# A change to a kernel

A Trainium2 kernel in raw Bass. Each change is traced through the code before it is run; then its result is given, and at the end why.

## The inputs

From the reference program:

~~~python
D_MODEL = 2048
BATCH = 1
SEQ = 256
DEPTH = 1
CHUNK = 64
PLE_DIM = 256
DN_HEADS = 16
DN_HEAD_DIM = 128
DN_WIDTH = DN_HEADS * DN_HEAD_DIM
SHORT_CONV = 4
CONV_CH = D_MODEL
CONV_KERNEL = 31
N_BRANCHES = 2
EPS = 1e-6
IN_SIZES = (3 * DN_WIDTH,
            DN_WIDTH,
            DN_HEADS,
            DN_HEADS,
            2 * CONV_CH,
            CONV_CH,
            N_BRANCHES * D_MODEL)
IN_COLS = sum(IN_SIZES)
N_HEADS = 16
QK_NOPE_DIM = 128
ROPE_DIM = 64
V_HEAD_DIM = 128
Q_LORA_RANK = 512
KV_LORA_RANK = 512
MLA_WIDTH = N_HEADS * V_HEAD_DIM
CONV_WIDTH = D_MODEL
CONV_K = 3
ROPE_THETA = 10000.0
RMS_EPS = 1e-6
BLOCK_Q = 128
IN_SPLIT = [
    Q_LORA_RANK,
    KV_LORA_RANK,
    ROPE_DIM,
    MLA_WIDTH,
    CONV_WIDTH,
    CONV_WIDTH,
    CONV_WIDTH,
    CONV_WIDTH,
    D_MODEL,
    D_MODEL,
]
IN_TOTAL = sum(IN_SPLIT)
_drawn_inputs = setup_inputs
def setup_inputs(seed=0):
    out = dict(first_inputs(seed))
    for name, value in second_inputs(seed + 1).items():
        if name != "x":
            out[name + "_2"] = value
    return out
def setup_inputs(seed=0):
    import zlib
    import numpy as np
    out = dict(_drawn_inputs(seed))
    spreads = {}
    factors = {'b_gate': 8.0,
     'b_dw': 2.892,
     'ln_b': 6.536,
     'pre_norm_g_2': 2.822,
     'q_a_norm_g_2': 8.0,
     'kv_a_norm_g_2': 8.0,
     'post_norm_g_2': 5.432}
    for name, (base, spread) in spreads.items():
        noise = np.random.default_rng([zlib.crc32(name.encode()), seed]).standard_normal(out[name].shape)
        drawn = base * np.exp(spread * noise) if base else spread * noise
        out[name] = __import__('jax').numpy.asarray(drawn.astype(out[name].dtype))
    for name, factor in factors.items():
        out[name] = (out[name] * factor).astype(out[name].dtype)
    return out
~~~

## The kernel

This version passes the check below. Parts that the changes do not touch are left out, as marked.

~~~python
from contextlib import ExitStack
import concourse.bass as bass
from concourse import mybir
ALU = mybir.AluOpType
ACT = mybir.ActivationFunctionType
AX = mybir.AxisListType
F32 = mybir.dt.float32
F32R = mybir.dt.float32r
I32 = mybir.dt.int32
P = 128
TOK = 256
TT = TOK // P
D = 2048
KT = D // P
NB = 512
NJ = D // NB
CT = NB // P
CHUNK_KT = 4
CHUNK = CHUNK_KT * NB
HALF = CHUNK // 2
RAW = 4
HL = 4
LEAD = 3
LO_CREDIT = 2 * RAW
EPS = 1e-6
ROW_BYTES = 512
OWN_BYTES = 49 * 1024
HEADS, DK = 16, 128
SEQ_CHUNK = 64
# ... lines 30 to 35 stand in the diff
CHUNK_ROWS = [slice(c * SEQ_CHUNK, (c + 1) * SEQ_CHUNK) for c in range(TOK // 2 // SEQ_CHUNK)]
EARLY, LATE = slice(0, SEQ_CHUNK // 2), slice(SEQ_CHUNK // 2, SEQ_CHUNK)
BLK = SEQ_CHUNK // 2
BLOCKS = [slice(b * BLK, (b + 1) * BLK) for b in range(P // BLK)]
TURN = 32
TURN_LANDED = 16 * (P // TURN)
TURNS_YA = NJ
TURNS_FC = TURNS_YA + NJ - 1
TURNS_YC = TURNS_FC + 2 * NJ
MTR_YA, MTR_ATTN, MTR_Y = 0, 1, 1 + NJ
PRAW_LANDED = 3 * 16 * (P // TURN)
SHORT = 4
PLE = 256
C_QKV = 0
C_Z = 3 * D
C_BA = C_Z + D
C_GLU = C_BA + 2 * HEADS
C_ZB = C_GLU + 2 * D
C_GATE = C_ZB + D
LORA = 512
NOPE, ROPE, VD = 128, 64, 128
QH = NOPE + ROPE
KVH = NOPE + VD
TAPS2 = 3
SCORES = 3 * P
C2_QA = 0
C2_KV = LORA
C2_KR = 2 * LORA
C2_ZM = C2_KR + ROPE
C2_CIN = C2_ZM + D
C2_BG = C2_CIN + D
C2_CG = C2_BG + D
C2_ZC = C2_CG + D
C2_GM = C2_ZC + D
C2_GC = C2_GM + D
ROPE_THETA = 10000.0
TWO_PI = 6.283185307179586
TWO_PI_1, TWO_PI_2, TWO_PI_3 = 6.28125, 0.001934051513671875, 1.255665914356996e-06
PI_BELOW = 3.1415925
ATT_SCALE = (NOPE + ROPE) ** -0.5
R_DW, R_BDW, R_LNG, R_LNB, R_GPRE, R_GPRE2, R_CW2, R_SC = 0, 31, 32, 33, 34, 35, 36, 40
N_ROWS = R_SC + 3 * SHORT
SQ_X, SQ_LN, SQ_MIX, SQ_PLE, SQ_PLE1, SQ_X2, SQ_OUT, SQ_OUT1 = range(1, 9)
RSTD_X, RSTD_LN, RSTD_MIX, RSTD_PLE, RSTD_PLE1, RSTD_X2, RSTD_QA, RSTD_KV, RSTD_OUT, RSTD_OUT1 = range(1, 11)
OP_HT, OP_X1, OP_H2, OP_LAT = 0, NJ, 2 * NJ, 3 * NJ
OP_M, OP_ATTN, OP_Y = 0, NJ, 2 * NJ
ROWS_X = TT
ROWS_PLE = ROWS_X + TT * NJ
TANH_ZB, TANH_Z, TANH_PLE, TANH_ZC, TANH_ZM = 0, NJ, 2 * NJ, 3 * NJ, 4 * NJ
ONCE_TAPS, ONCE_RDIAG, ONCE_P_LO, ONCE_KR, ONCE_KR_SCALED, ONCE_KRT = range(1, 7)
LANDED_P, LANDED_X2_OUT, LANDED_X2 = 16, 32, 48
TILE0_DONE, TILE0_TR = range(1, 3)
TILE0_TANH, TILE0_HI = 1, 1
TILE0_GATED, TILE0_READY, TILE0_LO = 1, 2, 2
MASK_IDENT, MASK_TRI, MASK_LVL, MASK_CAUSAL = range(1, 5)
PREP_GPRE, PREP_NARROW, PREP_BA, PREP_PC, PREP_GLOG, PREP_KEND, PREP_ANGLE = range(1, 8)
# ... lines 92 to 154 left out
class Chain:
    def __init__(self, eng, sem):
        self.eng, self.sem, self.n = eng, sem, 0
    def inc(self, ins):
        ins.then_inc(self.sem, 1)
        self.n += 1
    def wait(self, lag=0):
        if self.n > lag:
            self.eng.wait_ge(self.sem, self.n - lag)
    def link(self, ins):
        self.inc(ins)
        self.wait()
    def step(self):
        self.eng.sem_inc(self.sem, 1)
        self.n += 1
        self.wait()
    def restart(self):
        if self.n:
            self.step()
            self.eng.sem_clear(self.sem)
        self.n = 0
def build_layer(nc, t, out):
# ... lines 177 to 179 left out
    def sem(name):
        if name not in sems:
            sems[name] = ctx.enter_context(nc.semaphore(name))
        return sems[name]
# ... lines 184 to 186 left out
        return nc.dram_tensor(name, shape, dt, kind="Internal").ap()
    def kp(w):
        return w.rearrange("(kt p) n -> p kt n", p=P)
    w_in, w_in2 = kp(t["w_in"][0]), kp(t["w_in_2"])
    w_br_a, w_br_b, w_out = kp(t["w_br_a"][0]), kp(t["w_br_b"][0]), kp(t["w_out"][0])
    w_ple_gate, w_ple_proj = kp(t["w_ple_gate"][0]), kp(t["w_ple_proj"][0])
    w_q_b, w_kv_b = kp(t["w_q_b_2"]), kp(t["w_kv_b_2"])
    w_o_mla, w_o_conv, w_out2 = kp(t["w_o_mla_2"]), kp(t["w_o_conv_2"]), kp(t["w_out_2"])
    tok = lambda a: a.rearrange("(t p) n -> p t n", p=P)
    gate_dram = dram("gate_spill", (2, NJ, P, TT * NB))
    uT_dram = dram("conv_branch_spill", (2, NJ, P, CT * TOK), F32R)
    oT_dram = dram("delta_branch_spill", (2, NJ, P, CT * TOK), F32R)
    cT_dram = dram("short_conv_spill", (2, NJ, P, CT * TOK), F32R)
    o_dram = dram("attention_spill", (NJ, P, TT * NB))
    egc_dram = dram("decay_spill", (TT, HEADS, P))
    praw_dram = dram("projection_spill", (3, TOK, NB))
    turn_dram = dram("turn_spill", (TOK, NB))
    p_dram = dram("softmax_spill", (P, GH * SCORES))
    x2_dram = dram("residual_spill", (TOK, D))
    with ctx:
        ident = sb("ident", [P, P])
        tri_incl = sb("tri_incl", [P, P])
        strict_lo = sb("strict_lo", [P, P])
        same = sb("same", [P, P])
        half_ones = sb("half_ones", [P, 2, P])
        lvl = sb("lvl", [P, LEVELS - 1, BLK])
        ident_b = sb("ident_b", [P, BLK])
        own_half = sb("own_half", [P, 2])
        m1u = sb("m1u", [P, SEQ_CHUNK])
        tri_c, ident_c = sb("tri_c", [P, SEQ_CHUNK]), sb("ident_c", [P, SEQ_CHUNK])
        ones_mean = sb("ones_mean", [P, P])
        pc = sb("pc", [P, KT, N_ROWS])
        pc2 = sb("pc2", [P, N_ROWS2])
        lnh = sb("lnh", [P, KT, 2])
        neg_half = sb("neg_half", [P, 1])
        beta = sb("beta", [P, TT, HEADS])
        qbeta = sb("qbeta", [P, TT, HEADS])
        glog = sb("glog", [P, TT, HEADS])
        egc = sb("egc", [P, TT, HEADS])
        egcT = sb("egcT", [P, TT * HEADS])
        kend = sb("kend", [P, TT, HEADS])
        egl = sb("egl", [P, TT, 2, HEADS])
        cos_t, sin_t = sb("cos_t", [P, TT, ROPE // 2]), sb("sin_t", [P, TT, ROPE // 2])
        stat = sb("stat", [P, 64])
        def to_row(name):
            gap = -nc.sbuf_base % ROW_BYTES
            if gap:
                sb(name, [P, gap // 4])
        to_row("pad_small")
        raw = sb("raw", [P, RAW, CHUNK])
        w_hi = sb("w_hi", [P, HL, HALF], F32R)
        w_lo = sb("w_lo", [P, HL, HALF], F32R)
        r1h, r1l = sb("r1h", [P, KT, TOK], F32R), sb("r1l", [P, KT, TOK], F32R)
        arena_at = nc.sbuf_base
        assert arena_at % ROW_BYTES == 0 and OWN_BYTES % ROW_BYTES == 0
        with ExitStack() as st:
# ... lines 243 to 248 stand in the diff
            bgt = s1("bgt", [P, 2, NB])
            th0 = s1("th0", [P, TT, NB])
            sz0 = s1("sz0", [P, TT, NB])
            narrow_t = sz0[:, 0, 0:TOK]
            lvl_wide = th0[:].rearrange("p t n -> p (t n)")[:, 0:(LEVELS - 1) * P].rearrange("p (l n) -> p l n", l=LEVELS - 1)
            m1u_wide = th0[:].rearrange("p t n -> p (t n)")[:, (LEVELS - 1) * P:LEVELS * P]
            pcw = s1("pcw", [P, CT, TAPS + 1])
            bat = s1("bat", [P, TT, 2 * HEADS])
            ba_tmp = s1("ba_tmp", [P, 6, TT, HEADS])
            ba_const = s1("ba_const", [P, 2, HEADS])
            rope_f = s1("rope_f", [P, 6, TT, ROPE // 2])
            pos_i = s1("pos_i", [P, TT], I32)
            pos_f = s1("pos_f", [P, TT])
            inv_f = s1("inv_f", [P, ROPE // 2])
            own_end = delta_at = arena_at + OWN_BYTES
            s1("pad_to_delta", [P, (own_end - nc.sbuf_base) // 4])
            with ExitStack() as st2:
                xt = sb("xt", [P, TT, D], F32, st2)
                crow = sb("crow", [P, SLOTS, P], F32, st2)
            y = s1("y", [P, KT, TOK])
            szT = s1("szT", [P, KT, TOK])
            lnsq = s1("lnsq", [P, CT, TOK])
            lnt = s1("lnt", [P, CT, TOK])
            luh, lul = s1("luh", [P, CT, TOK], F32R), s1("lul", [P, CT, TOK], F32R)
            var = s1("var", [P, TT])
            rows = s1("rows", [P, TOK])
            rdiag = s1("rdiag", [P, TT, P])
        with ExitStack() as st:
            s1 = lambda n, shape, dt=F32: sb(n, shape, dt, st)
            praw = s1("praw", [P, TT, NB])
            cpad = s1("cpad", [P, GH, SHORT - 1 + TOK])
            cy = s1("cy", [P, GH, TOK])
            cth = s1("cth", [P, TT, NB])
            kT, us = s1("kT", [P, GH, TOK]), s1("us", [P, TT, GH, DK])
            ktok, qT = s1("ktok", [P, TT, GH, DK]), s1("qT", [P, GH, TOK])
            kbe, ke = s1("kbe", [P, TT, GH, DK]), s1("ke", [P, TT, GH, DK])
            vb = s1("vb", [P, TT, GH, DK])
            sz = s1("sz", [P, TT, GH, DK])
            wq4 = s1("wq4", [P, 3, GH, SHORT])
            dcol = s1("dcol", [P, 13, TT, GH])
            degl = s1("degl", [P, TT, 2, GH])
            assert nc.sbuf_base <= own_end, (nc.sbuf_base, own_end)
            s1("pad_to_delta2", [P, max(1, (own_end - nc.sbuf_base) // 4)])
            osq, wT = s1("osq", [P, TT, GH, P]), s1("wT", [P, TT, GH, P])
            otok, qdT = s1("otok", [P, TT, GH, P]), s1("qdT", [P, GH, TOK])
            decT, xs, bf, uinv, tinv = [s1(n, [P, TT, GH, SEQ_CHUNK]) for n in ("decT", "xs", "bf", "uinv", "tinv")]
            qkT = s1("qkT", [P, TT, GH, SEQ_CHUNK])
            state = s1("state", [P, GH, DK])
            oh, ol = s1("oh", [P, GH, TOK], F32R), s1("ol", [P, GH, TOK], F32R)
            bdiag = wT[:].rearrange("p t h i -> p (t h i)")[:, 0:TT * GH * SEQ_CHUNK].rearrange("p (m i) -> p m i", i=SEQ_CHUNK)
            gm = xs
            halves_of = lambda tile: [tile[:].rearrange("p t h i -> p (t h i)")[:, n * TT * GH * BLK:(n + 1) * TT * GH * BLK]
                                      .rearrange("p (m i) -> p m i", i=BLK) for n in range(2)]
            (tinv_b, uinv_b), xs_b = halves_of(tinv), halves_of(xs)[0]
            egc_rep = osq[:].rearrange("p t h d -> p (t h d)").rearrange("p (h n) -> p h n", h=GH)
# ... lines 304 to 367 left out
        def _(sp):
# ... lines 369 to 378 left out
            def load_block(ph, bl, w, col, i=0, cl=None):
                cl = 4 * bl if cl is None else cl
                for c in range(KT // CHUNK_KT):
                    load(ph, cl + c, w[:, CHUNK_KT * c:CHUNK_KT * (c + 1), bass.ds(col, NB)], i)
# ... lines 383 to 394 left out
            taps, whole = rows(t["w_dw"][0]), TAPS // ROW_SLOT
            sp.dma_start(crow[:, 0:whole], taps[0:whole * P].rearrange("(s p) c -> p s c", p=P)).then_inc(sem("rows_landed"), 16)
            sp.dma_start(place(whole * ROW_SLOT, TAPS % ROW_SLOT), taps[whole * P:]).then_inc(sem("rows_landed"), 16)
# ... lines 398 to 429 left out
            with sp.Fori(0, NJ) as i:
                ph = PH["FC"]
                load(ph, 0, w_q_b[:, :, bass.ds(i * (GH * QH), NB)], i)
                load(ph, 1, w_q_b[:, :, bass.ds(i * (GH * QH) + (GH * QH - NB), NB)], i)
                load(ph, 2, w_kv_b[:, :, bass.ds(i * (GH * KVH), NB)], i)
                load(ph, 3, w_kv_b[:, :, bass.ds(i * (GH * KVH) + NB, NB)], i)
# ... lines 436 to 454 left out
        def _(pool):
# ... lines 456 to 460 left out
            pool.sem_inc(sem("mask_ready"), 1)
            c.link(g.memset(neg_half[:], -0.5))
            def rsqrt(dst, src, scale, ready, value, post=None, half=None, square=None):
                pool.wait_ge(ready, value)
                n = src.shape[-1]
                c.link(g.tensor_scalar(dst, src, scale, EPS, ALU.mult, ALU.add))
# ... lines 467 to 472 left out
                pool.sem_inc(sem("rstd_ready"), 1)
# ... lines 474 to 490 left out
            c.link(g.memset(half_ones[:], 0.0))
            for n in range(2):
                c.link(g.memset(half_ones[n * SEQ_CHUNK:(n + 1) * SEQ_CHUNK, n, :], 1.0))
            c.link(g.memset(ones_mean[:], 1.0 / D))
            pool.sem_inc(sem("mask_ready"), 1)
            c.link(g.memset(lvl_wide, 0.0))
            c.link(g.memset(m1u_wide, 0.0))
            for l in range(LEVELS - 1):
                s = 4 << l
                v = lvl_wide[:, l, :].rearrange("p (b s) -> p b s", s=s)
                c.link(g.memset(v[:, :, 0:s // 2], 1.0))
                c.link(g.affine_select(out=v, in_=v, compare_op=ALU.is_ge, fill=0.0, base=-s // 2,
                                       pattern=[[-s, P // s], [0, s]], channel_multiplier=1))
                c.link(g.affine_select(out=v, in_=v, compare_op=ALU.is_ge, fill=0.0, base=s - 1,
                                       pattern=[[s, P // s], [0, s]], channel_multiplier=-1))
            v = m1u_wide.rearrange("p (b s) -> p b s", s=2)
            c.link(g.affine_select(out=v[:, :, 1], in_=v[:, :, 1], compare_op=ALU.not_equal, fill=1.0, base=0,
                                   pattern=[[-2, P // 2]], channel_multiplier=1))
            for rows_ in CHUNK_ROWS:
                c.inc(g.tensor_copy(m1u[rows_], m1u_wide[rows_, rows_]))
                c.inc(g.tensor_copy(tri_c[rows_], tri_incl[rows_, rows_]))
                c.inc(g.tensor_copy(ident_c[rows_], ident[rows_, rows_]))
            c.wait()
            c.link(g.memset(own_half[:], 0.0))
            for b, block_rows in enumerate(BLOCKS):
                c.link(g.memset(own_half[block_rows, b % 2:b % 2 + 1], 1.0))
            for b in BLOCKS:
                c.link(g.tensor_copy(lvl[b], lvl_wide[b, :, b]))
                c.link(g.tensor_copy(ident_b[b], ident[b, b]))
            c.wait()
            pool.sem_inc(sem("mask_ready"), 1)
            def read_quarters(land, src, landed):
                for q in range(P // TURN):
                    pool.dma_start(land[q * TURN:(q + 1) * TURN].rearrange("p (m c) -> p m c", c=P),
                                   src[:, q * P:(q + 1) * P].rearrange("(m t) c -> t m c", t=TURN)).then_inc(landed, 16)
            def turn(src, land, n):
                pool.dma_start(tok(turn_dram), src).then_inc(sem("turn_out"), 16)
                pool.wait_ge(sem("turn_out"), 16 * n)
                read_quarters(land, turn_dram, sem("turn_landed"))
            def praw_out(i, n):
                pool.wait_ge(acc_free[n % 2], freed(PH["QKVZ"], n, i))
                c.step()
                pool.dma_start(tok(praw_dram[n]), praw[:]).then_inc(sem("praw_out"), 16)
            def praw_back(i, n):
                pool.wait_ge(sem("praw_out"), i * 48 + 16 * (n + 1) - 48)
                c.step()
                read_quarters(praw[:].rearrange("p t n -> p (t n)"), praw_dram[n], sem("praw_landed"))
            def bias(i):
                pool.dma_start(bgt[:, 0, :], t["b_gate"][0, bass.ds(i * NB, NB)].partition_broadcast(P)).then_inc(sem("bias_landed"), 16)
                pool.dma_start(bgt[:, 1, :], t["b_gate"][0, bass.ds(i * NB + D, NB)].partition_broadcast(P)).then_inc(sem("bias_landed"), 16)
            def gates_out(i):
                for kind, tile in ((0, gtA), (1, gtB)):
                    pool.wait_ge(sem(f"gate{kind}_ready"), i + 1)
                    pool.dma_start(gate_dram[kind, bass.ds(i, 1)].rearrange("a p n -> p (a n)"),
                                   tile[:].rearrange("p t n -> p (t n)")).then_inc(sem("gate_out"), 16)
            bias(0)
# ... lines 547 to 552 stand in the diff
            pool.wait_ge(sem("egc_turned"), 1)
            for a in range(P // 32):
                pool.dma_start(egc_dram.rearrange("t h n -> (t h) n")[:, a * 32:(a + 1) * 32], egcT[a * 32:(a + 1) * 32]).then_inc(sem("egc_out"), 16)
            def turn_gate(j):
                pool.wait_ge(acc_free[j % 2], freed(PH["ZB"], j))
                if j:
                    pool.wait_ge(sem("szT_ready"), j)
                turn(sz0[:], u[:].rearrange("p t n -> p (t n)"), j + 1)
            pool.wait_ge(sem("uT_tr"), NJ)
            for j in range(NJ - 1):
                turn_gate(j)
            rsqrt(var[:], var[:], 1.0 / PARTS, sem("square_ready"), SQ_LN)
            turn_gate(NJ - 1)
            def ln_out(q):
                pool.wait_ge(sem("ln_lo"), q + 1)
                for n, tile in ((0, luh), (1, lul)):
                    pool.dma_start(uT_dram[n, q], tile[:].rearrange("p a b -> p (a b)")).then_inc(sem("uT_out"), 16)
            def inverse_norm(i, dst, src, n):
                pool.wait_ge(sem("qk_square"), i * 2 + (n + 1))
                c.step()
                c.link(g.tensor_scalar(dcol[:, src], dcol[:, src], 0.25, EPS, ALU.mult, ALU.add))
                c.link(g.tensor_tensor(dcol[:, dst], dcol[:, src], neg_half[:, 0:1].to_broadcast([P, TT, GH]), ALU.pow))
            def columns_q(i):
                heads = bass.ds(i * GH, GH)
                inverse_norm(i, 0, 8, 0)
                c.link(g.tensor_scalar(dcol[:, 0], dcol[:, 0], 0.5 * DK ** -0.5, None, ALU.mult))
                c.link(g.tensor_copy(dcol[:, 4], egc[:, :, heads]))
                c.link(g.tensor_copy(dcol[:, 7], glog[:, :, heads]))
                pool.sem_inc(sem("decay_cols"), 1)
            def columns_k(i, first):
                heads = bass.ds(i * GH, GH)
                if not first:
                    pool.wait_ge(sem("scan_ready"), i * SCAN)
                    c.step()
                c.inc(g.tensor_copy(degl[:], egl[:, :, :, heads]))
                c.link(g.tensor_copy(dcol[:, 3], dcol[:, 0]))
                c.link(g.tensor_tensor(dcol[:, 12], dcol[:, 3], dcol[:, 3], ALU.mult))
                inverse_norm(i, 1, 9, 1)
                c.inc(g.tensor_tensor(dcol[:, 6], dcol[:, 9], dcol[:, 1], ALU.mult))
                c.link(g.tensor_tensor(dcol[:, 2], dcol[:, 1], dcol[:, 1], ALU.mult))
                c.link(g.tensor_tensor(dcol[:, 1], dcol[:, 2], qbeta[:, :, heads], ALU.mult))
                c.link(g.tensor_tensor(dcol[:, 5], dcol[:, 1], kend[:, :, heads], ALU.mult))
                pool.sem_inc(sem("cols_ready"), 1)
            def decay_rows(i):
                heads = bass.ds(i * GH, GH)
                for x in range(TT):
                    pool.dma_start(egc_rep[:, :, x * P:(x + 1) * P], egc_dram[x, heads].partition_broadcast(P)).then_inc(sem("egc_landed"), 16)
            def delta_norm(d):
                pool.wait_ge(sem("o_square"), d + 1)
                c.step()
                c.link(g.tensor_tensor(dcol[:, 10], dcol[:, 11], dcol[:, 12], ALU.mult))
                c.link(g.tensor_scalar(dcol[:, 10], dcol[:, 10], 1.0 / DK, EPS, ALU.mult, ALU.add))
                c.link(g.tensor_tensor(dcol[:, 10], dcol[:, 10], neg_half[:, 0:1].to_broadcast([P, TT, GH]), ALU.pow))
                c.link(g.tensor_tensor(dcol[:, 10], dcol[:, 10], dcol[:, 3], ALU.mult))
                pool.sem_inc(sem("o_rstd"), 1)
            def delta_out(d):
                pool.wait_ge(sem("oT_lo"), 2 * (d + 1))
                for n, tile in ((0, oh), (1, ol)):
                    pool.dma_start(oT_dram[n, bass.ds(d, 1)].rearrange("a p n -> p (a n)"),
# ... lines 612 to 626 left out
            c.restart()
            with pool.Fori(1, NJ - 1) as i:
# ... lines 629 to 639 left out
                c.restart()
# ... lines 641 to 655 left out
            def load_gate(kind, j, n):
                src = gate_dram[kind, bass.ds(j, 1)].rearrange("a p n -> p (a n)")
# ... lines 658 to 703 left out
            pool.sem_inc(sem("mask_ready"), 1)
            rsqrt(stat[:, 48:50], stat[:, 44:46], 1.0 / LORA, acc_free[0], freed(PH["QA"], 0))
            rsqrt(stat[:, 50:52], stat[:, 46:48], 1.0 / LORA, acc_free[1], freed(PH["KVA"], 0))
            pool.sem_inc(sem("ost_free"), 1)
            pool.sem_inc(sem("ct_free"), 1)
            c.restart()
# ... lines 710 to 717 left out
            for i in range(NJ):
                turn_softmax(i)
                pool.wait_ge(sem("ost_ready"), i + 1)
                c.step()
                pool.dma_start(o_dram[bass.ds(i, 1)].rearrange("a p n -> p (a n)"), ost[:].rearrange("p t h d -> p (t h d)")).then_inc(sem("o_out"), 16)
                pool.wait_ge(sem("o_out"), i * 16 + 16)
                pool.sem_inc(sem("ost_free"), 1)
# ... lines 725 to 729 left out
                c.step()
                for n, r in enumerate((r1h, r1l)):
                    pool.dma_start(cT_dram[n, bass.ds(i, 1)].rearrange("a p n -> p (a n)"),
                                   r[:, 2 * CT:3 * CT].rearrange("p a b -> p (a b)")).then_inc(sem("cT_out"), 16)
                pool.wait_ge(sem("cT_out"), i * 32 + 32)
                pool.sem_inc(sem("ct_free"), 1)
                c.restart()
# ... lines 737 to 752 left out
        def _(act):
# ... lines 754 to 788 left out
            def decays_softplus():
# ... lines 790 to 794 left out
                act.sem_inc(sem("table_ready"), 1)
            def decays_exp():
# ... lines 797 to 800 left out
                act.sem_inc(sem("table_ready"), 1)
            def decays_kend():
                act.wait_ge(sem("prep_ready"), PREP_KEND)
                c.link(A(kend[:], kend[:], ACT.Exp))
                act.sem_inc(sem("table_ready"), 1)
            def rope_sines():
# ... lines 807 to 809 left out
                act.sem_inc(sem("table_ready"), 1)
# ... lines 811 to 818 left out
            def upad_copy(i):
                act.wait_ge(sem("uT_tr"), i + 1)
                c.inc(nc.scalar.copy(upad[:, 0:2, TAPS - 1:], X[:, 0].rearrange("p (a b) -> p a b", a=2)))
                c.link(nc.scalar.copy(upad[:, 2:4, TAPS - 1:], X[:, 1].rearrange("p (a b) -> p a b", a=2)))
                const = lambda a, r: pc[:, bass.ds(i * CT + a, 1), r:r + 1].rearrange("p a n -> p (a n)")
                for a in range(CT):
                    ins = A(ycur[:, a], upad[:, a, 0:TOK], ACT.Identity, scale=const(a, R_DW), bias=const(a, R_BDW))
                    if a < CT - 1:
                        c.inc(ins)
                sig(ins, "upad_ready", i + 1)
# ... lines 829 to 851 left out
            c.restart()
            with act.Fori(0, ph.iters) as i:
# ... lines 854 to 865 left out
                c.restart()
# ... lines 867 to 878 left out
            c.restart()
# ... lines 880 to 897 left out
            def own(ph, hl, i, first):
                for n, (evac, _, pad, (_, conv_end), silu, back) in enumerate(OWN_FIRST if first else OWN):
                    if hl == back + 1 and n < 2:
# ... lines 901 to 912 left out
                        c.wait()
# ... lines 914 to 950 left out
            def delta(hl, dv):
# ... lines 952 to 990 left out
                if hl in (18, 20, 22, 24):
# ... lines 992 to 999 left out
                    c.wait()
# ... lines 1001 to 1016 left out
            def ln_value(step):
                q, n = divmod(step, 4)
# ... lines 1019 to 1034 left out
            for hl in range(ph.hn):
# ... lines 1036 to 1055 left out
                for step in range(4 * NJ):
                    if hl == LN_VALUE[step]:
                        ln_value(step)
            z_tanh(ph, 0, True)
            act.wait_ge(sem("uT_out"), 32 * NJ)
            c.restart()
            with act.Fori(1, NJ) as i:
# ... lines 1063 to 1068 left out
                c.restart()
# ... lines 1070 to 1122 left out
            def projected(n):
# ... lines 1124 to 1126 left out
                c.wait()
# ... lines 1128 to 1211 left out
            c.restart()
# ... lines 1213 to 1220 left out
            for i in range(ph.iters):
# ... lines 1222 to 1251 left out
                c.restart()
            ph = PH["FG"]
            for i in range(ph.iters):
                for hl in range(ph.hn):
# ... lines 1256 to 1258 left out
                    if hl == 8:
                        half_tanh(thm[:, :, bass.ds(i * NB, NB)], 0, used(ph, 7, i), half=half_rstd2)
                half_tanh(thc[:, :, bass.ds(i * NB, NB)], 1, used(ph, 15, i), half=half_rstd2)
# ... lines 1262 to 1304 left out
        def _(dve):
# ... lines 1306 to 1335 left out
            def gated(dst, tanh, s, done, free):
                dve.wait_ge(w_used, done)
                for x in range(TT):
                    V.scalar_tensor_tensor(dst(x), tanh(x), 1.0, acc[:, s, x], ALU.add, ALU.mult).then_inc(acc_free[s], 1)
                dve.wait_ge(acc_free[s], free)
            dve.sem_inc(lo_ready, LO_CREDIT)
            c.inc(V.memset(upad[:, :, 0:TAPS - 1], 0.0))
            c.wait()
            dve.sem_inc(sem("conv_done"), 1)
# ... lines 1345 to 1350 left out
            sig(V.tensor_tensor(stat[:, 0:2], stat[:, 40:42], stat[:, 42:44], ALU.add), "square_ready", SQ_X)
            dve.wait_ge(sem("rows_tr"), TR_GAINS)
            c.link(V.tensor_copy(pc[:, :, R_LNG:R_LNG + N_GAINS], X[:, 3, 0:N_GAINS * KT].rearrange("p (r k) -> p k r", k=KT)))
            dve.sem_inc(sem("prep_ready"), 1)
# ... lines 1355 to 1357 left out
            def rope_angles():
# ... lines 1359 to 1363 left out
                c.link(V.tensor_scalar(f(1), f(0), 1.0 / TWO_PI, MAGIC, ALU.mult, ALU.add))
                c.link(V.tensor_scalar(f(1), f(1), -MAGIC, None, ALU.add))
                c.link(V.scalar_tensor_tensor(f(2), f(1), -TWO_PI_1, f(0), ALU.mult, ALU.add))
                c.link(V.scalar_tensor_tensor(f(2), f(1), -TWO_PI_2, f(2), ALU.mult, ALU.add))
                c.link(V.scalar_tensor_tensor(f(2), f(1), -TWO_PI_3, f(2), ALU.mult, ALU.add))
                c.link(V.tensor_scalar(f(2), f(2), PI_BELOW, -PI_BELOW, ALU.min, ALU.max))
                dve.sem_inc(sem("prep_ready"), 1)
            def rope_cosines():
# ... lines 1372 to 1374 left out
                c.link(V.tensor_scalar(ct, ct, -2.0, 1.0, ALU.mult, ALU.add))
            def columns():
# ... lines 1377 to 1380 left out
                c.inc(V.tensor_scalar(pc[:, :, R_DW:R_DW + TAPS], pc[:, :, R_DW:R_DW + TAPS], 0.5, None, ALU.mult))
                c.inc(V.tensor_scalar(lnh[:], pc[:, :, R_LNG:R_LNG + 2], 0.5, None, ALU.mult))
                c.link(V.tensor_scalar(pc2[:, R2_DN:R2_DN + 1], pc2[:, R2_DN:R2_DN + 1], 0.5, None, ALU.mult))
                dve.sem_inc(sem("prep_ready"), 1)
            def stationary_lo(hi, lo, kt, src, gain, ready, value):
                dve.wait_ge(sem(ready), value)
                for a in range(2):
                    ins = V.scalar_tensor_tensor(lo[:, kt + a], src[:, a * TOK:(a + 1) * TOK], gain(kt + a),
                                                 hi[:, kt + a].bitcast(F32), ALU.mult, ALU.subtract)
                    if a == 0:
                        c.inc(ins)
                return ins
            def x_lo(m):
                sig(stationary_lo(r1h, r1l, 2 * m, X[:, m % 4], lambda kt: pc[:, kt, R_GPRE:R_GPRE + 1], "op_hi", 2 * OP_HT + m + 1), "op_lo", 2 * OP_HT + m + 1)
            dve.wait_ge(sem("rstd_ready"), RSTD_X)
            x_scaled(0)
            split(0)
            x_lo(0)
            x_lo(1)
            split(1)
            x_scaled(1)
            split(2)
            def narrow_copy():
                dve.wait_ge(w_used, used(PH["BA"], 0))
                sig(V.tensor_copy(narrow_t[0:2 * HEADS], X[0:2 * HEADS, 3, 0:TOK]), "prep_ready", PREP_NARROW)
            def decays_in():
                dve.wait_ge(sem("rows_tr"), TR_NARROW)
                dve.wait_ge(sem("small_landed"), 64)
                ba = X[:, 3, 0:TT * 2 * HEADS].rearrange("p (t n) -> p t n", t=TT)
                a_in = bat[:, :, HEADS:2 * HEADS]
                c.inc(V.tensor_copy(bat[:, :, 0:HEADS], ba[:, :, 0:HEADS]))
                c.link(V.tensor_tensor(a_in, ba[:, :, HEADS:2 * HEADS], rep(ba_const[:, 1, :], TT), ALU.add))
                c.link(V.tensor_scalar(ba_tmp[:, 1], a_in, -1.0, None, ALU.mult))
                c.inc(V.tensor_tensor(ba_tmp[:, 2], ba_tmp[:, 1], a_in, ALU.min))
                c.link(V.tensor_scalar(ba_tmp[:, 5], a_in, 0.0, None, ALU.max))
                dve.sem_inc(sem("prep_ready"), 1)
            def decays_log():
                dve.wait_ge(sem("table_ready"), TABLE_SOFTPLUS)
                c.link(V.tensor_scalar(beta[:], ba_tmp[:, 0], 0.5, 0.5, ALU.mult, ALU.add))
                c.inc(V.tensor_scalar(qbeta[:], beta[:], 0.25, None, ALU.mult))
                c.link(V.tensor_tensor(ba_tmp[:, 5], ba_tmp[:, 5], ba_tmp[:, 4], ALU.add))
                c.link(V.scalar_tensor_tensor(glog[:], ba_tmp[:, 5], -1.0, rep(ba_const[:, 0, :], TT), ALU.mult, ALU.mult))
                dve.sem_inc(sem("prep_ready"), 1)
            def decays_end():
                dve.wait_ge(sem("table_ready"), TABLE_EXP)
                n16 = TT * HEADS
                kf = kend[:].rearrange("p t h -> p (t h)")
                c.link(V.tensor_copy(kf, X[:, 3, 96:96 + n16]))
                c.link(V.tensor_tensor(kf, kf, X[:, 3, 64:64 + n16], ALU.subtract))
                dve.sem_inc(sem("prep_ready"), 1)
                sig(V.transpose(egcT[:], egc[:].rearrange("p t h -> p (t h)")), "egc_turned", 1)
            def glu(ph, bl, i, sg_free, value):
                dve.wait_ge(acc_free[0], sg_free)
                if value is not None:
                    dve.wait_ge(sem("uT_tr"), value)
                gated(lambda x: u[:, x], lambda x: sg[:, x], 1, used(ph, 8 * bl + 7, i), freed(ph, bl, i))
            def gate_bias(kind, ph, bl, i, value):
                dve.wait_ge(sem("bias_landed"), 32 * value)
                dve.wait_ge(w_used, used(ph, 8 * bl + 7, i))
                for x in range(TT):
                    V.tensor_tensor((gtA, gtB)[kind][:, x], acc[:, kind, x], bgt[:, kind, :], ALU.add).then_inc(acc_free[kind], 1)
            def tap(k, cur, src, w, out):
# ... lines 1443 to 1448 stand in the diff
                    for k, a, i in steps[n * (slot - first) // m:n * (slot - first + 1) // m]:
                        tap(k, ycur[:, a], upad[:, a], pcw[:, a, :], y[:, bass.ds(i * CT + a, 1)].rearrange("p a n -> p (a n)"))
            ph = PH["GLU0"]
            for hl in range(ph.hn):
                if hl + 2 < KT // 2:
                    x_lo(hl + 2)
                if hl in (1, 3):
                    x_scaled(2 + hl // 2)
                ahead(ph, hl)
            ahead(PH["BA"], 0)
            narrow_copy()
            ph = PH["GLU1"]
            for hl in range(ph.hn):
                ahead(ph, hl)
                if hl == 1:
                    decays_in()
                if hl == 2:
                    columns()
                if hl == 3:
                    decays_log()
                if hl == 6:
                    decays_end()
            glu(ph, 0, 0, freed(PH["GLU0"], 0), None)
# ... lines 1472 to 1483 stand in the diff
                        gate_bias(0, ph, 0, i, i + 1)
# ... lines 1485 to 1490 stand in the diff
                c.restart()
            ph = PH["GT3"]
            LAST = NJ - 1
            steps = [(k, a, LAST) for k in range(1, TAPS) for a in range(CT)]
            tap.apart = CT
            for hl in range(ph.hn):
                ahead(ph, hl)
                if hl == 0:
                    c.link(V.tensor_copy(pcw[:], pc[:, LAST * CT:, 0:TAPS + 1]))
                    rope_angles()
                if hl == 3:
                    rope_cosines()
                if hl == 4:
                    dve.wait_ge(sem("upad_ready"), NJ)
                if hl == 8:
                    gate_bias(0, ph, 0, 0, NJ)
                conv_steps(steps, hl, 4, 44)
            gate_bias(1, ph, 1, 0, NJ)
            ph = PH["ZB"]
            def z_gate(j):
                dve.wait_ge(sem("tanh_ready"), TANH_ZB + j + 1)
                gated(lambda x: sz0[:, x], lambda x: th0[:, x], j % 2, used(PH["ZB"], 8 * j + 7), freed(PH["ZB"], j))
            q4 = lambda tile, q: tile[:, CT * q:CT * (q + 1)]
            row4 = rep(rows[:], CT)
            def ln_centered(q):
                dve.wait_ge(sem("rows_ready"), 2)
                V.tensor_tensor(q4(y, q), q4(y, q), row4, ALU.subtract).then_inc(sem("ln_centered"), 1)
            def ln_norm(q):
                dve.wait_ge(sem("rows_ready"), 3)
                dve.wait_ge(sem("ln_centered"), NJ)
                V.tensor_tensor(q4(y, q), q4(y, q), row4, ALU.mult).then_inc(sem("ln_norm"), 1)
            def gate_turned(j):
                sig(turned(szT[:, j * CT:(j + 1) * CT], u[:].rearrange("p t n -> p (t n)"), j + 1), "szT_ready", j + 1)
            for hl in range(ph.hn):
                ahead(ph, hl)
                if at_block(hl, 1) is not None:
                    z_gate(at_block(hl, 1))
                if at_block(hl, 7) is not None:
                    gate_turned(at_block(hl, 7))
                conv_steps(steps, 16 + hl, 4, 44)
                if 16 + hl == 44:
                    c.wait()
                    dve.sem_inc(sem("conv_done"), 1)
                if hl == LN_MEAN + 2:
                    ln_centered(0)
            c.restart()
            ph = PH["QKVZ"]
            def short_conv(hl, n, conv, conv_end, value, tap0):
                if hl == conv:
                    dve.wait_ge(sem("cpad_ready"), value)
                    if tap0:
                        dve.wait_ge(sem("tap0_ready"), n + 1)
                steps, m = [(k, h) for k in range(tap0, SHORT) for h in range(GH)], conv_end - conv + 1
                for k, h in steps[len(steps) * (hl - conv) // m:len(steps) * (hl - conv + 1) // m]:
                    c.wait(GH - 1)
                    win, w = cpad[:, h, k:k + TOK], wq4[:, n, h, k:k + 1]
                    if k == 0:
                        c.inc(V.tensor_scalar(cy[:, h], win, w, None, ALU.mult))
                    else:
                        c.inc(V.scalar_tensor_tensor(cy[:, h], win, w, cy[:, h], ALU.mult, ALU.add))
                if hl == conv_end:
                    c.wait()
                    dve.sem_inc(sem("conv4_done"), 1)
            def own(ph, hl, i, tap0=0):
                if hl == 26:
                    c.link(V.tensor_copy(wq4[:, 2], pc[:, bass.ds(i * GH, GH), R_SC + 2:N_ROWS:3]))
                if hl == 0:
                    for n in range(2):
                        c.link(V.tensor_copy(wq4[:, n], pc[:, bass.ds(i * GH, GH), R_SC + n:N_ROWS:3]))
                    if tap0:
                        dve.sem_inc(sem("once_ready"), 1)
                for n, (_, _, pad, (conv, conv_end), silu, back) in enumerate(OWN_FIRST if tap0 else OWN):
# ... lines 1563 to 1567 left out
                    if hl == silu and n < 2:
                        dve.wait_ge(sem("cth_ready"), i * 3 + (n + 1))
                        sig(V.scalar_tensor_tensor(flat((qT, kT)[n]), flat(cth), 1.0, flat(cy), ALU.add, ALU.mult), "s_ready", i * 2 + (n + 1))
                    if hl == back + 2 and n < 2:
                        dve.wait_ge(sem("tok_ready"), i * 2 + (n + 1))
                        sig(V.tensor_reduce(col(8 + n), cy[:].rearrange("p a n -> p (a n)").rearrange("p (m d) -> p m d", d=DK), AX.X, ALU.add),
# ... lines 1574 to 1580 left out
            def delta(hl, dv):
# ... lines 1582 to 1587 left out
                if hl == 2:
                    sig(V.tensor_tensor(th(ke), th(ktok), over(col(5), DK), ALU.mult), "k_scaled", dv(1, 1))
                    c.wait()
# ... lines 1591 to 1603 left out
                for l in range(LEVELS):
# ... lines 1605 to 1611 left out
                    if hl == 7 + 2 * l:
# ... lines 1613 to 1626 left out
                        c.wait()
                if V_CONV[0] <= hl <= V_CONV[1]:
                    short_conv(hl, 2, *V_CONV, dv(3, 3), 0)
                def v_silu(x):
# ... lines 1631 to 1633 left out
                    sig(V.scalar_tensor_tensor(v, v, 1.0, cy[:, :, at], ALU.add, ALU.mult), "v_ready", dv(2, x + 1))
                if hl in (10, 11):
                    v_silu(hl - 10)
                for n in range(NCH):
                    x, (rows, out_rows) = n // 2, scan_rows(n)
                    if hl == 17 + 2 * n and n:
# ... lines 1640 to 1646 left out
                        c.wait()
                    if hl == 18 + 2 * n and n < NCH - 1:
# ... lines 1649 to 1651 left out
                        else:
                            for h in range(GH):
                                ins = V.scalar_tensor_tensor(state[:, h], state[:, h], degl[:, x, n % 2, h:h + 1],
                                                             X[:, 0, h * DK:(h + 1) * DK], ALU.mult, ALU.add)
# ... lines 1656 to 1658 left out
                            c.wait()
                if hl == 25:
                    dve.wait_ge(sem("o_sq"), dv(2, 1))
                    sig(V.tensor_reduce(col(11), th(osq), AX.X, ALU.add), "o_square", dv(1, 1))
# ... lines 1663 to 1673 left out
            dve.sem_inc(sem("conv4_done"), 1)
            for hl in range(ph.hn):
# ... lines 1676 to 1688 left out
                if hl == 4:
# ... lines 1690 to 1692 left out
                    c.wait()
                    dve.sem_inc(sem("once_ready"), 1)
                if hl in LN_NORM:
                    ln_norm(LN_NORM.index(hl))
                if hl in LN_SILU:
                    q = LN_SILU.index(hl)
                    dve.wait_ge(sem("ln_value"), 2 * CT * (q + 1))
                    sig(V.scalar_tensor_tensor(q4(y, q), lnt[:], 1.0, lnsq[:], ALU.add, ALU.mult), "ln_silu", q + 1)
# ... lines 1701 to 1708 left out
            c.restart()
            with dve.Fori(1, NJ) as i:
# ... lines 1711 to 1716 left out
                c.restart()
            ph = PH["YB"]
            dv = lambda per, n: (NJ - 1) * per + n
            def branch_b(j):
# ... lines 1721 to 1723 left out
                dve.sem_inc(sem("gy_ready"), 1)
# ... lines 1725 to 1730 left out
            def merge(j):
# ... lines 1732 to 1734 left out
                sig(V.tensor_tensor(mtmp, mtmp, gy[:, :, j * NB:(j + 1) * NB], ALU.add), "m_ready", OP_M + j + 1)
# ... lines 1736 to 1782 left out
            sig(V.tensor_reduce(stat[:, 4:6], squares(16), AX.X, ALU.add), "square_ready", SQ_MIX)
# ... lines 1784 to 1788 left out
            def residual(j):
                js = slice(j * NB, (j + 1) * NB)
                dve.wait_ge(sem(f"tile_landed{j % 2}"), 64 + 16 * (j // 2 + 1))
                c.inc(V.scalar_tensor_tensor(mix[:, 0, js], mix[:, 0, js], stat[:, 6:7], xres[:, j % 2, 0], ALU.mult, ALU.add))
                sig(V.scalar_tensor_tensor(mix[:, 1, js], mix[:, 1, js], stat[:, 7:8], xres[:, j % 2, 1], ALU.mult, ALU.add), "op_ready", j + 1)
# ... lines 1794 to 1806 left out
            def ple(j):
                js = slice(j * NB, (j + 1) * NB)
                dve.wait_ge(sem("tanh_ready"), TANH_PLE + j + 1)
                for x in range(TT):
                    V.scalar_tensor_tensor(e[:, x, js], pth[:, x], 1.0, e[:, x, js], ALU.add, ALU.mult).then_inc(acc_free[j % 2], 1)
                dve.wait_ge(acc_free[j % 2], freed(ph, j))
                dve.sem_inc(sem("ple_gated"), 1)
# ... lines 1814 to 1830 left out
            def ple_last(x):
# ... lines 1832 to 1835 left out
                V.scalar_tensor_tensor(e[:, x, last], pth[:, x], 1.0, e[:, x, last], ALU.add, ALU.mult).then_inc(acc_free[1], 1)
                dve.wait_ge(acc_free[1], freed(ph, NJ - 1) - (TT - 1) + x)
                dve.sem_inc(sem("tile0_dve") if x == 0 else sem("ple_gated"), 1)
            def last_gain(x):
                c.link(V.tensor_tensor(xres[:, 0, x], e[:, x, last], gple[:, last], ALU.mult))
            def row_sum(x):
                dve.wait_ge(sem("row_sq"), ROWS_PLE - TT + x + 1)
                sig(V.tensor_reduce(stat[:, 8 + x:9 + x], squares(24)[:, x:x + 1], AX.X, ALU.add), "square_ready", SQ_PLE + x)
            def x2_part(x, j):
                js = slice(j * NB, (j + 1) * NB)
                return V.scalar_tensor_tensor(mix[:, x, js], gained(j)[:, x], stat[:, 10 + x:11 + x], mix[:, x, js], ALU.mult, ALU.add)
# ... lines 1847 to 1883 left out
            def rope(x1, x2, dst, cos, sin, t1, t2):
# ... lines 1885 to 1889 left out
                c.link(V.tensor_tensor(dst[..., ROPE // 2:], t1, t2, ALU.add))
# ... lines 1891 to 1895 left out
            for hl in range(PH["QA"].hn):
# ... lines 1897 to 1903 left out
                if hl == 7:
                    dve.wait_ge(sem("row_sq"), ROWS_PLE + TT * NJ)
                    sig(V.tensor_reduce(stat[:, 12:14], squares(32), AX.X, ALU.add), "square_ready", SQ_X2)
# ... lines 1907 to 1930 left out
            c.restart()
            def conv_branch(i):
                c.link(turned(zsT, turn_land, 2 * i + 2 + TURNS_FC))
                c.link(V.scalar_tensor_tensor(flat(c3), flat(zsT), 0.5, flat(c3), ALU.mult, ALU.mult))
                dve.sem_inc(sem("c_ready"), 1)
# ... lines 1936 to 1938 left out
            for i in range(ph.iters):
                for hl in range(ph.hn):
# ... lines 1941 to 1949 left out
                    if hl == 0:
                        c.link(V.tensor_copy(wc2[:], pc[:, bass.ds(i * CT, CT), R_CW2:R_CW2 + TAPS2]))
                    if hl == 5:
# ... lines 1953 to 1957 left out
                        dve.sem_inc(sem("qr_ready"), 1)
# ... lines 1959 to 1961 left out
                    if hl == 12:
                        dve.wait_ge(sem("sc_done"), i + 1)
                        c.link(V.tensor_tensor(sc[:], X[:, 0:GH, 0:SCORES], rep(amask[:], GH), ALU.add))
# ... lines 1965 to 1984 left out
                    if hl in (30, 31):
                        steps = [(k, a) for k in range(TAPS2) for a in range(CT)]
                        for k, a in steps[6 * (hl - 30):6 * (hl - 29)]:
                            c.wait(CT - 1)
                            win, w = u2pad[:, a, k:k + TOK], wc2[:, a, k:k + 1]
                            if k == 0:
                                c.inc(V.tensor_scalar(c3[:, a], win, w, None, ALU.mult))
                            else:
                                c.inc(V.scalar_tensor_tensor(c3[:, a], win, w, c3[:, a], ALU.mult, ALU.add))
# ... lines 1994 to 1999 left out
                c.restart()
# ... lines 2001 to 2025 left out
            def merge2(j):
                js = slice(j * NB, (j + 1) * NB)
                gated(lambda x: thz[:, x], lambda x: thc[:, x, js], j % 2, used(PH["YC"], 8 * j + 7), freed(PH["YC"], j))
                sig(V.tensor_tensor(thz[:], thz[:], thm[:, :, js], ALU.add), "m_ready", OP_Y + j + 1)
# ... lines 2030 to 2063 left out
            def last_gain(x):
                js = slice((NJ - 1) * NB, NJ * NB)
                dve.wait_ge(acc_free[1], freed(ph, NJ - 1) - (TT - 1) + x)
                sig(V.tensor_reduce(stat[:, 60 + x:61 + x], squares(52)[:, x:x + 1], AX.X, ALU.add), "square_ready", SQ_OUT + x)
                c.link(V.tensor_tensor(outst[:, x, js], outst[:, x, js], gpost2[:, js], ALU.mult))
            def finished(x, j):
                js = slice(j * NB, (j + 1) * NB)
                sig(V.scalar_tensor_tensor(outst[:, x, js], outst[:, x, js], stat[:, 62 + x:63 + x], x2r[:, x, js], ALU.mult, ALU.add),
# ... lines 2072 to 2084 left out
        def _(pe):
# ... lines 2086 to 2152 left out
            pe.sem_inc(w_used, HL)
# ... lines 2154 to 2599 left out
~~~

## The check

Each version is built for the chip and then run in the instruction-level simulator with its race detector on. The run must end, and the outputs must be finite and agree with the reference within bounds. A version can fail by a data race, a semaphore race, a deadlock, NaN or inf, wrong values, a read of memory that it has not written, or a refusal by the build. The simulator fills memory that was never written with NaN and refuses most reads of bytes that still belong to an earlier tile.

## Change 1, to the kernel above

~~~diff
--- before.py
+++ after.py
@@ -30,6 +30,7 @@
 GH = 4
 TURNS = [h for m in range(GH // 2) for h in (m, m + GH // 2)]
 TAPS = 31
+POOL_TAPS, POOL_A = range(21, TAPS), 3
 LEVELS = 5
 NCH = TOK // SEQ_CHUNK
 SCAN = 2 * (NCH - 1)
@@ -243,6 +244,7 @@
             s1 = lambda n, shape, dt=F32: sb(n, shape, dt, st)
             upad = s1("upad", [P, CT, TAPS - 1 + TOK])
             ycur = s1("ycur", [P, CT, TOK])
+            ypool = s1("ypool", [P, TOK])
             sg = s1("sg", [P, TT, NB])
             u = s1("u", [P, TT, NB])
             gtA, gtB = s1("gtA", [P, TT, NB]), s1("gtB", [P, TT, NB])
@@ -547,6 +549,16 @@
             c.restart()
             with pool.Fori(0, PH["GLU"].iters) as i:
                 gates_out(i)
+                pool.wait_ge(sem("taps_copied"), i + 1)
+                pool.wait_ge(sem("upad_ready"), i + 1)
+                for k in POOL_TAPS:
+                    win, w = upad[:, POOL_A, k:k + TOK], pcw[:, POOL_A, k:k + 1]
+                    if k == POOL_TAPS[0]:
+                        ins = g.tensor_scalar(ypool[:], win, w, None, ALU.mult)
+                    else:
+                        ins = g.scalar_tensor_tensor(ypool[:], win, w, ypool[:], ALU.mult, ALU.add)
+                    c.link(ins)
+                pool.sem_inc(sem("pool_taps"), 1)
                 pool.wait_ge(sem("gate_out"), 32 * i + 32)
                 bias(i + 1)
             gates_out(3)
@@ -1443,6 +1455,10 @@
                 c.wait(tap.apart - 1)
                 win = src[..., k:k + TOK]
                 c.inc(V.scalar_tensor_tensor(out if k == TAPS - 1 else cur, win, w[:, k:k + 1], cur, ALU.mult, ALU.add))
+            def add_pool_taps(i):
+                dve.wait_ge(sem("pool_taps"), i + 1)
+                c.wait(tap.apart - 1)
+                c.inc(V.tensor_tensor(y[:, bass.ds(i * CT + POOL_A, 1)].rearrange("p a n -> p (a n)"), ycur[:, POOL_A], ypool[:], ALU.add))
             def conv_steps(steps, slot, first, last):
                 n, m = len(steps), last - first + 1
                 if first <= slot <= last:
@@ -1472,12 +1488,13 @@
             ph = PH["GLU"]
             c.restart()
             with dve.Fori(0, ph.iters) as i:
-                steps = [(k, a, i) for k in range(1, TAPS) for a in range(CT)]
-                tap.apart = CT
+                steps = [(k, a, i) for k in range(1, TAPS) for a in range(CT) if a != POOL_A or k not in POOL_TAPS]
+                tap.apart = CT - 1
                 for hl in range(ph.hn):
                     ahead(ph, hl, i)
                     if hl == 0:
                         c.link(V.tensor_copy(pcw[:], pc[:, bass.ds(i * CT, CT), 0:TAPS + 1]))
+                        dve.sem_inc(sem("taps_copied"), 1)
                     if hl == 4:
                         dve.wait_ge(sem("upad_ready"), i + 1)
                     if hl == 8:
@@ -1485,6 +1502,7 @@
                     if hl == 16:
                         gate_bias(1, ph, 1, i, i + 1)
                     conv_steps(steps, hl, 4, 31)
+                add_pool_taps(i)
                 c.wait()
                 dve.sem_inc(sem("conv_done"), 1)
                 glu(ph, 3, i, freed(ph, 2, i), i + 1)
~~~

### Trace

1. The diff, hunk by hunk.
 - Constants: `POOL_TAPS` is 21..30 and `POOL_A` is 3.
 - SBUF: `ypool` [128, 256] F32, 1024 bytes per partition, sits after `ycur`; the tiles after it shift.
 - Pool loop `pool.Fori(0, PH["GLU"].iters)`: waits on `taps_copied` and `upad_ready`, ten `c.link` instructions on `upad`, `pcw`, `ypool`, then an increment of `pool_taps`.
 - DVE: new `add_pool_taps`, which reads `ycur[:, 3]` and `ypool` and writes a slice of `y`.
 - DVE loop: `steps` drops (k 21..30, a 3), `tap.apart` becomes 3, `taps_copied` is incremented after the `pcw` copy, and `add_pool_taps(i)` runs before `conv_done`.

2. Space. The own region in bytes: upad 4576, ycur 4096, ypool 1024, sg 4096, u 4096, gtA and gtB 8192, bgt 4096, th0 4096, sz0 4096, pcw 512, bat 256, ba_tmp 768, ba_const 128, rope_f 1536, pos_i 8, pos_f 8, inv_f 128. The sum is 41712 against `OWN_BYTES` = 50176. `pad_to_delta` shrinks by 1024 and stays positive, so `y`, `xt` and everything behind them keep their addresses.

3. Do the shifted tiles meet the second scope badly? `ypool` lies at 8672..9696, under `cy`. Its last reader is DVE at GLU's last trip, ahead of GT3 and ZB. `u` now ends at 17888, inside `kT`. `kT` is written by DVE in QKVZ, after DVE's own reads of `u` in `gate_turned`, and the old `u` overlapped `kT` too. `pcw` moves from 37344 to 38368, and both places are inside `ke`, which DVE writes in `delta`. The writers of some of these tiles are in omitted lines; nothing printed conflicts.

4. Operands. Pool touches only SBUF, so the Trainium skill's rule that GpSimd has no PSUM access is kept. `win` is [128, 256], k + 256 reaches 286 at k = 30, which is upad's width. `w` is a [128, 1] pointer scalar. `pcw` columns 21..30 are taps, column 31 the bias. Whether the builder takes `scalar_tensor_tensor` on this engine is not shown by any printed Pool line, and the Trainium skill does not say; no printed line refuses it.

5. Arithmetic. For a = 3, ACT produces tap 0 with the bias, DVE adds taps 1..20 in `ycur[:, 3]`, and Pool sums 21..30. Tap 30 used to move the result to `y`; `add_pool_taps` now writes `y` at i * 4 + 3. Every tap occurs once. GT3 keeps all four channels and resets `tap.apart = CT`. The values are sound if the order holds.

6. DVE spacing. With `tap.apart` 3, `c.wait(2)` leaves at most two instructions outstanding. For k up to 20 the same channel recurs four steps later; for k from 21 three steps later. At the boundary, (21, a 0) follows (20, a 0) by four. `add_pool_taps` reads `ycur[:, 3]`, written at (20, 3), thirty instructions earlier. This is covered. The DVE loop ends in `c.restart()`, so its chain counts start at 0 every trip.

7. Cross-engine reuse. `pcw` copy: `c.link` waits for it, then `taps_copied` goes to i + 1. `upad`: the copies are followed by `c.link`, then the activations and `upad_ready`. On the way back, DVE waits for `pool_taps` before it increments `conv_done`, and rewrites `pcw` only in the next trip. Provided `pool_taps` means the Pool instructions have finished, the reuse of `upad`, `pcw` and `ypool` is ordered.

8. Deadlock? Pool first runs `gates_out(i)`, which needs gate1 after DVE slot 16. DVE waits for `pool_taps` only after slot 31. `bias(i + 1)` is issued after the taps and is needed at slot 8 of the next trip. For i = 0, 1, 2 this is a forward order. Part of ACT's body is left out, but the printed waits form no cycle.

9. Does `pool_taps` really mean finished? `c` is a `Chain`, and `c.restart()` precedes the loop, so n = 0 and the semaphore is 0. While the body is traced once, the ten links become `then_inc(sem, 1)` followed by `wait_ge(sem, 1)`, then 2, up to 10. These are constants; they do not depend on i.
 - Trip 0: the semaphore climbs 0 to 10, each wait is met by the instruction just issued. Right.
 - End of the body: the lines are `pool.sem_inc(sem("pool_taps"), 1)`, `pool.wait_ge(sem("gate_out"), 32 * i + 32)`, `bias(i + 1)`, and then `gates_out(3)` outside. No `c.restart()` stands inside. The body formerly used no chain at all, so it needed none; the other loops that use one end with `c.restart()`.
 - Trip 1: the semaphore starts at 10. The first `tensor_scalar` is issued and its `wait_ge(sem, 1)` passes at once. All waits 2..10 pass too, with the semaphore at 10 or more.
 - Trip 2: it starts near 20, with the same result.

10. Consequence in trip 1. Tap 22 reads and rewrites `ypool` while tap 21's write has no wait behind it. Then `pool.sem_inc(sem("pool_taps"), 1)` is a sequencer instruction. The Trainium skill's PSUM page states that such an increment fires after earlier instructions are dispatched, not completed. So `pool_taps` can reach 2 while Pool taps are still running. DVE's `wait_ge(sem("pool_taps"), 2)` then orders nothing about Pool's last write of `ypool`, and its `tensor_tensor` reads `ypool` unordered. The rewrite of `pcw` and ACT's rewrite of `upad` lose their order against Pool's reads in the same way. DVE may reach its read late enough that the values are right, but no edge exists for a race detector.

11. After the loop, Python has n = 10 while the semaphore holds 30 after three trips. The `rsqrt` links wait for 11, 12 and so on, all already met, so later Pool steps are unordered as well, up to a `restart` whose wait is also stale before its `sem_clear`. That is a semaphore hazard, but it comes later than trip 1's accesses.

12. Weighing. Space, shapes, tap coverage and DVE spacing hold. The certain fault is the missing chain reset in Pool's GLU loop: from the second trip `ypool` is read and rewritten by successive Pool instructions, and by DVE, without an effective wait. The expected first report is a data race on `ypool`; a semaphore race at the later clear ranks behind it, and a refusal of the Pool instruction by the build is a small remainder.

Verdict before the run: it fails with a data race (chance of passing: 5 in 100).

### Result

The version was refused by the build.

~~~text
ValueError: I-1093: Engine Pool is invalid for TensorScalarPtr instruction. Must be DVE. A scalar_tensor_tensor runs only on the Vector engine (DVE), and the compiler refuses the program. Use nc.vector.scalar_tensor_tensor
  line 2615, in kernel: build_layer(nc, t, out)
  line 456, in build_layer: @block.gpsimd
  line 559, in _: ins = g.scalar_tensor_tensor(ypool[:], win, w, ypool[:], ALU.mult, ALU.add)
~~~

## Trying a fix

The message refuses `g.scalar_tensor_tensor(ypool[:], win, w, ypool[:], ALU.mult, ALU.add)` at line 559: engine Pool is invalid for `TensorScalarPtr`, and the fused form runs only on DVE. Line 456 is the Pool block that holds it, line 2615 the call of `build_layer`. Change 1 added the line for taps 22 to 30. The repair must keep the sum on Pool, so it needs a product, an add and 1024 bytes for the product. `g.tensor_tensor` with `to_broadcast` already stands in `inverse_norm`; the first tap takes that form too, so no pointer scalar stays on Pool. A tile behind `inv_f` moves no other tile. Step 9 found a second fault, the missing reset of the Pool chain in this loop; `c.restart()` at the end of the body gives every trip's waits their meaning again.

~~~diff
--- before.py
+++ after.py
@@ -263,4 +263,5 @@
             pos_f = s1("pos_f", [P, TT])
             inv_f = s1("inv_f", [P, ROPE // 2])
+            ptap = s1("ptap", [P, TOK])
             own_end = delta_at = arena_at + OWN_BYTES
             s1("pad_to_delta", [P, (own_end - nc.sbuf_base) // 4])
@@ -554,12 +555,12 @@
                 for k in POOL_TAPS:
                     win, w = upad[:, POOL_A, k:k + TOK], pcw[:, POOL_A, k:k + 1]
-                    if k == POOL_TAPS[0]:
-                        ins = g.tensor_scalar(ypool[:], win, w, None, ALU.mult)
-                    else:
-                        ins = g.scalar_tensor_tensor(ypool[:], win, w, ypool[:], ALU.mult, ALU.add)
-                    c.link(ins)
+                    dst = ypool if k == POOL_TAPS[0] else ptap
+                    c.link(g.tensor_tensor(dst[:], win, w.to_broadcast([P, TOK]), ALU.mult))
+                    if k != POOL_TAPS[0]:
+                        c.link(g.tensor_tensor(ypool[:], ypool[:], ptap[:], ALU.add))
                 pool.sem_inc(sem("pool_taps"), 1)
                 pool.wait_ge(sem("gate_out"), 32 * i + 32)
                 bias(i + 1)
+                c.restart()
             gates_out(3)
             pool.wait_ge(sem("egc_turned"), 1)
~~~

Pool now issues only `tensor_tensor`, a form the kernel already uses there. The 19 links of a trip are waited for one by one, and the reset keeps waits 1 to 19 true in each trip, so `pool_taps` follows the last write. The sizes in the own region sum to 42736 of 50176 bytes. Remaining risks are the broadcast of a sliced `pcw` column, left-out waits by ACT on `conv_done`, and bytes that the later scope reuses; each looks small. Chance of passing: 84 in 100.

The patched version passed the check.

The run confirms that Pool's product and add get through the build and the check; the patched version was not run on a chip. The patch cures the fault for the check and keeps all ten taps on Pool, at the cost of a second instruction for nine of them and 1024 bytes. No run tested `c.restart()` alone; the message refuses the `scalar_tensor_tensor` branch.

## Why change 1 failed

The rule that decides the case comes from the message: `scalar_tensor_tensor` is an instruction of the Vector engine alone. It acts while the Pool program is being traced, so no semaphore value or address plays a part. Before the change taps 1 to 30 went through `V.scalar_tensor_tensor` in `tap` (tap 0 is ACT's), and issuing it on that engine protected the same arithmetic.

On a chip. The build refuses this version, so no program exists and nothing reaches a chip.

The trace in hindsight. Step 4 went wrong. It met the right question and closed it with "no printed line refuses it", which takes the absence of a rule as permission. Step 12 then left the refusal as a small remainder.

The printed code gave a hint: outside the change, every printed `scalar_tensor_tensor` goes through `V`. The printed Pool arithmetic before the change is `tensor_scalar`, `tensor_tensor` and copies, and `delta_norm` keeps its multiply and its scale-and-add separate.

Steps 9 to 11 rest on lines that do stand: ten links per trip, a count fixed when the body is traced, and no `c.restart()` in the loop. The stale waits from the second trip on are a likely second fault that no run has shown, since the build stopped first. The patched version does not have it, because its body ends in `c.restart()`. The reuse in step 7 depended on that same ordering.

In step 6 thirty instructions stand between (20, 3) and the final add, which is therefore the thirty-first after it. The conclusion is unchanged.

To carry over. When arithmetic moves from the Vector engine to Pool, check each instruction name against what that engine accepts, `scalar_tensor_tensor` above all, before tracing any ordering. When a chain is first used inside a `Fori` body, check also that the body restarts it.
